# A change to a kernel

A Trainium2 kernel in raw Bass. Each change is traced through the code before it is run; then its result is given, and at the end why.

## The inputs

From the reference program:

~~~python
D_MODEL = 1024
BATCH = 1
SEQ = 256
DEPTH = 2
DEC_BATCH = 1
DEC_SEQ = 1024
PAST_LEN = 512
GRID_W = 64
HEAD_DIM = 64
NA_HEADS = 4
NA_KH = 8
NA_KW = 16
DIFF_HEADS = 4
DIFF_QK_DIM = 32
DIFF_V_DIM = 2 * DIFF_QK_DIM
FNET_GROUPS = 4
FNET_GROUP_DIM = 64
SWA_HEADS = 4
SWA_KV_HEADS = 2
SWA_WINDOW = 128
D_FF = 4 * D_MODEL
Q_BLOCK = 128
ROPE_BASE = 10000.0
NORM_EPS = 1e-6
NEG_INF = -1e30
NA_WIDTH = NA_HEADS * HEAD_DIM
DIFF_QK_WIDTH = DIFF_HEADS * 2 * DIFF_QK_DIM
DIFF_WIDTH = DIFF_HEADS * DIFF_V_DIM
FNET_WIDTH = FNET_GROUPS * FNET_GROUP_DIM
SWA_WIDTH = SWA_HEADS * HEAD_DIM
SWA_KV_WIDTH = SWA_KV_HEADS * HEAD_DIM
MIX_WIDTH = NA_WIDTH + DIFF_WIDTH + FNET_WIDTH + SWA_WIDTH
IN_WIDTH = 3 * NA_WIDTH + 2 * DIFF_QK_WIDTH + DIFF_WIDTH + FNET_WIDTH + SWA_WIDTH + 2 * SWA_KV_WIDTH
kernel_name = 'hybrid_diffusion_prefix_trunk_step'
~~~

The reference program's inputs, by name, type and shape:

~~~text
x_prompt: float32 [1, 256, 1024]
x_sample: float32 [1, 1024, 1024]
cache_na_k: float32 [1, 2, 512, 4, 64]
cache_na_v: float32 [1, 2, 512, 4, 64]
cache_diff_k: float32 [1, 2, 512, 4, 64]
cache_diff_v: float32 [1, 2, 512, 4, 64]
cache_swa_k: float32 [1, 2, 512, 2, 64]
cache_swa_v: float32 [1, 2, 512, 2, 64]
c: float32 [1, 1024]
c_ctx: float32 [1024]
w_ada: float32 [2, 1024, 6144]
b_ada: float32 [2, 6144]
norm1_g: float32 [2, 1024]
norm2_g: float32 [2, 1024]
w_in: float32 [2, 1024, 2304]
na_rpb: float32 [2, 4, 15, 31]
diff_lq1: float32 [2, 32]
diff_lk1: float32 [2, 32]
diff_lq2: float32 [2, 32]
diff_lk2: float32 [2, 32]
diff_subln_g: float32 [2, 64]
w_fourier: float32 [2, 256, 256]
swa_sink: float32 [2, 4]
w_out: float32 [2, 1024, 1024]
w_mlp1: float32 [2, 1024, 4096]
w_mlp2: float32 [2, 4096, 1024]
final_g: float32 [1024]
~~~

## The kernel

This version passes the check below. Parts that the changes do not touch are left out, as marked.

~~~python
import math
from contextlib import ExitStack
import numpy as np
import concourse.bass as bass
from concourse import mybir
F32 = mybir.dt.float32
F32R = mybir.dt.float32r
ALU = mybir.AluOpType
ACT = mybir.ActivationFunctionType
AX = mybir.AxisListType
P = 128
D = 1024
KT = D // P
SEQ, LAT, PAST, DEPTH = 256, 1024, 512, 2
TOK = LAT + SEQ
KEYS = LAT + PAST + SEQ
GRID_W, NA_KH, NA_KW = 64, 8, 16
ROWS = LAT // GRID_W
HD = 64
W_IN = 2304
D_FF = 4096
# ... lines 22 to 24 left out
CHUNKS = [(0, 512), (512, 512), (1024, 256)]
NCH = len(CHUNKS)
UW = 256
FS = float(32) ** -0.5
QS = float(HD) ** -0.5
NU_IN, NU_OUT, NB = W_IN // UW, D // UW, D_FF // UW
U_LAYER = NU_IN + NU_OUT + 2 * NB
IN_UNITS = [("t", "A", "q"), ("t", "A", "k"), ("n", "na_v", 0), ("t", "B", "q"), ("t", "B", "k"), ("n", "df_v", 256),
# ... lines 33 to 38 stand in the diff
    return min(max(t - 2, 0), ROWS // 2 - 5)
def constants():
    c = {}
    eye = np.eye(P, dtype=np.float32)
# ... lines 43 to 69 left out
    c["swa_mask_q"] = np.concatenate([prev, np.zeros((P, P)), nxt], 1).astype(np.float32)
    c["swa_mask_k"] = np.concatenate([nxt.T, np.zeros((P, P)), prev.T], 1).astype(np.float32)
    sel = np.zeros((2, P, P), np.float32)
    sel[0, 64, 64:] = 1.0
# ... lines 74 to 80 stand in the diff
    return {0: 0, 1: 1, 6: 3, 7: 4}.get(t, 2)
def attention_jobs():
# ... lines 83 to 123 left out
JOBS = attention_jobs()
# ... lines 125 to 135 left out
ROW_LEAD, PIECE_LEAD, HEAD_LEAD = 3, 5, 8
# ... lines 137 to 139 left out
        at = STEP0[j] - PIECE_LEAD
# ... lines 141 to 180 left out
GROUPS = in_groups()
for _u in range(NU_IN):
# ... lines 183 to 185 left out
_t = _r = _n = 0
# ... lines 187 to 235 left out
STRIPS = [[(8, 49, 0, 1, NA_KW), (0, 8, 0, 0, NA_KW), (57, 7, 48, 0, NA_KW)],
          [(7, 49, 0, 1, NA_KW), (0, 7, 1, 1, 8), (56, 8, 49, 1, 8), (0, 16, 0, 0, 8), (48, 16, 56, 0, 8)]]
# ... lines 238 to 271 left out
NORMS = 2 * DEPTH + 1
FT = KT * NCH
# ... lines 274 to 280 stand in the diff
    def sem(name):
        return ctx.enter_context(nc.semaphore(name))
# ... lines 283 to 286 left out
    W0 = H0 + 2 * KT * TOK * 4
    C0 = W0 + 3 * 16384 + 8192
    cur = {"c": C0}
    def at(name, shape, dt, off):
        size = 4 * int(np.prod(shape[1:]))
        assert off + size <= top, (name, off + size, top)
        return nc.alloc_sbuf_tensor_at(name, shape, dt, offset=off).ap(), off + size
    def put(name, shape, dt=F32):
        ap, cur["c"] = at(name, shape, dt, cur["c"])
        cur["c"] = -(-cur["c"] // 32) * 32
        return ap
    xT, _ = at("xT", [P, KT, TOK], F32, X0)
    h_hi, _ = at("h_hi", [P, KT, TOK], F32R, H0)
    h_lo, _ = at("h_lo", [P, KT, TOK], F32R, H0 + KT * TOK * 4)
    w_hi, w_lo = [], []
    for s in range(3):
        a, o = at(f"w_hi{s}", [P, 2048], F32R, W0 + s * 16384)
        b, _ = at(f"w_lo{s}", [P, 2048], F32R, o)
        w_hi.append(a)
        w_lo.append(b)
    stage, _ = at("stage", [P, 2048], F32, W0 + 3 * 16384)
    ident = put("ident", [P, P])
    ident_r = put("ident_r", [P, P], F32R)
# ... lines 310 to 316 stand in the diff
    fin_a = put("fin_a", [P, KT, 2])
    zero8 = put("zero8", [P, 8])
    eps_c = put("eps_c", [P, 1])
    cond = put("cond", [P, KT, 2])
    lam_v = put("lam_v", [P, 4, 32])
    lam_s = put("lam_s", [P, 8])
# ... lines 323 to 329 left out
    sq = [put(f"sq{i}", [P, 512]) for i in range(2)]
    xr = [put(f"xr{i}", [P, 512]) for i in range(2)]
    hf = [put(f"hf{i}", [P, 512]) for i in range(2)]
    std = put("std", [P, 512])
    rstd = [put(f"rstd{i}", [P, 512]) for i in range(2)]
    TMP2 = cur["c"]
# ... lines 336 to 342 left out
    rp1 = put("rp1", [P, 512])
# ... lines 344 to 356 left out
    ada_w = []
    off = H0
# ... lines 359 to 365 stand in the diff
    off = W0
    fc_n, off = at("fc_n", [P, TOK // P, 256], F32, off)
    dft_t = []
    for s in range(NR_DFT):
        a, off = at(f"dft_t{s}", [P, 2, 512], F32, off)
        dft_t.append(a)
    w_f, off = at("w_f", [P, 2, 256], F32, off)
    dft_ch, off = at("dft_ch", [P, 2, P], F32, off)
    g_cs, off = at("g_cs", [P, 2, 2, 256], F32, off)
    assert off <= W0 + 2 * 16384
    off = H0
# ... lines 377 to 385 left out
        a, off = at(f"prob{s}", [P, 512], F32, off)
# ... lines 387 to 390 left out
    off = W0
    na_q0, off = at("na_q0", [P, 5 * 640], F32, off)
    na_k = []
    for c in range(2):
        a, off = at(f"na_k{c}", [P, 6 * 512], F32, off)
        na_k.append(a)
    o_b, off = at("o_b", [P, 2, TOK], F32, off)
    o_ad, off = at("o_ad", [P, TOK], F32, off)
    sb = []
    for s in range(2):
        a, off = at(f"sb{s}", [P, 512], F32, off)
# ... lines 402 to 410 left out
    f_ab, _ = at("f_ab", [P, 4, 512], F32, cur["c"])
# ... lines 412 to 418 left out
    y_nat, _ = at("y_nat", [P, TOK // P, D], F32, W0)
    bank = ctx.enter_context(nc.psum_tensor("bank", [P, 8, 512], F32))
    def scratch(name, shape):
        return nc.dram_tensor(name, shape, F32).ap()
# ... lines 423 to 426 left out
    s_den, s_rden = scratch("s_den", [16, TOK]), scratch("s_rden", [16, TOK])
    s_ones = scratch("s_ones", [1, KEYS])
    s_toe = scratch("s_toe", [DEPTH, 4, 2, GRID_W, BR * GRID_W])
    toe_neg, toe_in = sem("toe_neg"), sem("toe_in")
# ... lines 431 to 441 stand in the diff
    stage_full, whi_rdy, wlo_rdy, w_used = sem("stage_full"), sem("whi_rdy"), sem("wlo_rdy"), sem("w_used")
    n_sq, n_squ, n_std, n_rs, n_t, n_f, n_hi, n_lo = (sem("n_sq"), sem("n_squ"), sem("n_std"), sem("n_rs"), sem("n_t"),
                                                      sem("n_f"), sem("n_hi"), sem("n_lo"))
# ... lines 445 to 451 left out
    cache_in = sem("cache_in")
# ... lines 453 to 470 left out
    lam_d, lam_e = sem("lam_d"), sem("lam_e")
# ... lines 472 to 482 left out
    def settle(e):
        e.sem_inc(seen, 1)
    def barrier(e, k):
        settle(e)
        e.drain().then_inc(phase, 1)
        e.wait_ge(phase, 5 * k)
        settle(e)
    SLOT_OUT = [2, 0, 1, 2]
    def unit_slot(n):
        if n < NU_IN:
            return n % 3
        if n < NU_IN + NU_OUT:
            return SLOT_OUT[n - NU_IN]
        b, down = divmod(n - NU_IN - NU_OUT, 2)
        return 2 if down else b % 2
# ... lines 498 to 509 left out
    def lo_unit(dve, l, n, slot):
        dve.wait_ge(whi_rdy, l * U_LAYER + n + 1)
        dve.tensor_tensor(w_lo[slot], stage, w_hi[slot].bitcast(F32), ALU.subtract).then_inc(wlo_rdy, 1)
# ... lines 513 to 519 left out
    w_ada_v = I["w_ada"].rearrange("l (k p) n -> l p k n", p=P)
    def norm_act(act, nn, x_at, final=None):
        def squares(c):
            c0, n = CHUNKS[c]
            x_at(act, c)
            for k in range(KT):
                i = (nn * NCH + c) * KT + k
                act.wait_ge(n_squ, i + 1)
                act.activation(sq[k % 2][:, :n], xT[:, k, c0:c0 + n], ACT.Square).then_inc(n_sq, 1)
            act.wait_ge(n_squ, (nn * NCH + c + 1) * KT + CREDIT)
            act.wait_ge(n_rs, nn * NCH + c + 1 + 1)
            act.activation(std[:, :n], bank[:, 6 + c % 2, :n], ACT.Sqrt, bias=eps_c, scale=1.0 / D).then_inc(n_std, 1)
        def upper(c):
            c0, n = CHUNKS[c]
            for k in range(KT):
                i = (nn * NCH + c) * KT + k
                act.wait_ge(n_f, i + 1 + CREDIT)
                act.activation(h_hi[:, k, c0:c0 + n], hf[k % 2][:, :n], ACT.Copy).then_inc(n_hi, 1)
        squares(0)
        for c in range(NCH):
            if c + 1 < NCH:
                squares(c + 1)
            if final:
# ... lines 543 to 548 stand in the diff
            i = (nn * NCH + c) * KT + k
            if k == 0:
                pe.wait_ge(n_std, nn * NCH + c + 1)
            pe.wait_ge(n_sq, i + 1)
            pe.matmul(bank[:, 6 + c % 2, :n], ones, sq[k % 2][:, :n], start=(k == 0),
                      stop=(k == KT - 1)).then_inc(n_squ, 1)
    def norm_dve(dve, nn, final=False):
        for c in range(NCH):
            c0, n = CHUNKS[c]
            q = nn * NCH + c
            dve.wait_ge(n_std, q + 1 + CREDIT)
            if c >= 2:
                dve.wait_ge(n_t, (q - 1) * KT)
            dve.reciprocal(rstd[c % 2][:, :n], std[:, :n]).then_inc(n_rs, 1)
            dve.wait_ge(n_rs, q + 1 + CREDIT)
            def lower(k):
                dve.wait_ge(n_hi, q * KT + k + 1 + CREDIT)
                dve.tensor_tensor(h_lo[:, k, c0:c0 + n], hf[k % 2][:, :n], h_hi[:, k, c0:c0 + n].bitcast(F32),
                                  ALU.subtract).then_inc(n_lo, 1)
            for k in range(KT):
                i = q * KT + k
                dve.wait_ge(n_f, i + 1)
                dve.tensor_tensor(xr[k % 2][:, :n], xT[:, k, c0:c0 + n], rstd[c % 2][:, :n], ALU.mult).then_inc(n_t, 1)
                if k and not final:
                    lower(k - 1)
            if not final:
                lower(KT - 1)
    def norm_pool(pool, nn, scale, shift, final=False):
        for c in range(NCH):
            n = CHUNKS[c][1]
            cd = 1 if c == 2 else 0
            for k in range(KT):
# ... lines 581 to 588 left out
                pool.tensor_scalar(hf[k % 2][:, :n], xr[k % 2][:, :n], scale(k, cd), shift(k, cd), ALU.mult,
                                   ALU.add).then_inc(n_f, 1)
# ... lines 591 to 593 left out
        return (min(t // 4, 2) + 1) * KT
# ... lines 595 to 619 stand in the diff
            sp.dma_start(lam_i, bass.AP(tensor=I["k_lam_init"].tensor, offset=l, ap=[[0, P], [1, 1]])
                         ).then_inc(small_in, 16)
            for i, nm in enumerate(("diff_lq1", "diff_lk1", "diff_lq2", "diff_lk2")):
                sp.dma_start(lam_v[:, i], bass.AP(tensor=I[nm].tensor, offset=l * 32, ap=[[0, P], [1, 32]])
                             ).then_inc(small_in, 16)
            sp.dma_start(sink_c, bass.AP(tensor=I["swa_sink"].tensor, offset=l * 4, ap=[[0, P], [1, 4]])
                         ).then_inc(small_in, 16)
            for hh in range(2):
# ... lines 628 to 633 stand in the diff
                if g["form"] != "n":
                    s = g["hi"] % 2
                    sp.wait_ge(zlo_rdy, l * NT + g["hi"] + 1)
                    what, kind, row = g["dst"]
                    dst = (s_q if what == "q" else s_k)[kind]
# ... lines 639 to 658 left out
            for g in GROUPS:
                if g["form"] == "cache":
                    if g["i"]:
# ... lines 662 to 670 stand in the diff
                        sp.wait_ge(n_lo, l * (2 * NCH * KT) + (NCH * KT + CREDIT))
# ... lines 672 to 674 left out
                    sp.dma_start(rope_t[r % 2], I["k_rope"][kd, :, :, g["c"] * 512:(g["c"] + 1) * 512].rearrange(
                        "s p n -> p s n")).then_inc(rope_in[r % 2], 16)
# ... lines 677 to 687 stand in the diff
                tab, cc = (I["k_dft_lat"], c0) if c < 2 else (I["k_dft_ctx"], 0)
# ... lines 689 to 779 left out
            for v in range(NV):
# ... lines 781 to 786 left out
                    load_values(v + 1)
# ... lines 788 to 795 stand in the diff
                        load_bias(hh, w)
# ... lines 797 to 849 left out
            def load_next_mods(b):
                if b:
                    sp.wait_ge(nx_mac, b * 2 * KT)
                else:
                    sp.wait_ge(n_lo, 2 * NCH * KT + CREDIT)
                    sp.dma_start(b_col, I["b_ada"][1].rearrange("(j p) -> p j", p=P)).then_inc(nx_in, 16)
                sp.dma_start(nx_w, w_ada_v[1, :, :, b * NX:(b + 1) * NX]).then_inc(nx_in, 16)
            for b in range(NB):
                load_up(b)
# ... lines 859 to 865 stand in the diff
            sp.dma_start(dst, y_nat[:, t]).then_inc(y_out, 16)
        sp.wait_ge(y_out, (TOK // P) * 16)
    SMALL0, SMALL = 0, 8
    @block.gpsimd
    def _(pool):
# ... lines 871 to 881 stand in the diff
                pool.wait_ge(zf_rdy, l * NR + r + 1)
                pool.wait_ge(rope_in[r % 2], l * R_USES[r % 2] * 16 + (r // 2 + 1) * 16)
                pool.wait_ge(zr_rdy, l * NR + r + 1)
                pool.tensor_tensor(rp2[r % 2], zf[r % 2], rope_t[r % 2][:, 0], ALU.mult).then_inc(rp_2, 1)
            for g in GROUPS:
                if g["i"] and GROUPS[g["i"] - 1]["form"] == "rope":
# ... lines 888 to 895 stand in the diff
                kind, h, half, _, _ = JOBS[v * NCH]
                o = slice(64 * (h % 2), 64 * (h % 2) + 64)
                raw = o_raw[v % 2][o]
                pool.wait_ge(rden_in, l * NV * 16 + (v + 1) * 16)
                if kind != "B":
                    done = sum(1 for p in PAIRS if p < v) * NCH
                    if done:
                        pool.wait_ge(ao_h, l * NAO + done)
                        pool.wait_ge(ao_l, l * NAO + done)
                    settle(pool)
                    pool.tensor_tensor(o_ad[o], raw, rden[o], ALU.mult).then_inc(o_mul, 1)
                elif half == 0:
                    pool.tensor_tensor(o_b[o, h // 2], raw, rden[o], ALU.mult).then_inc(o_mul, 1)
                else:
                    pool.wait_ge(o_mul, l * NV + v)
                    settle(pool)
                    pool.tensor_tensor(raw, raw, rden[o], ALU.mult).then_inc(o_diff, 1)
                    pool.wait_ge(o_diff, l * 4 + h + 1)
                    pool.tensor_tensor(o_b[o, h // 2], o_b[o, h // 2], raw, ALU.add).then_inc(o_mul, 1)
# ... lines 915 to 918 left out
            for u in range(NU_OUT):
                if u == 1:
                    pool.wait_ge(f_o, (l + 1) * NCH * 2)
                n = NU_IN + u
                hi_unit(pool, l, n, unit_slot(n), unit_prev(n))
            n = NU_IN + NU_OUT
# ... lines 925 to 930 stand in the diff
                    n_ = CHUNKS[c][1]
                    for m in range(2):
                        x = b * 6 + (c * 2 + m)
                        buf = (bb * 3 + c) % 2
                        pool.wait_ge(sqr_rdy, l * M_LAYER + x + 1 + CREDIT)
# ... lines 936 to 942 left out
                if not last:
                    u = NU_IN + NU_OUT + b * 2 + 3
                    hi_unit(pool, l, u, 2, u - 2)
            for i in range(NB // 2 - 1):
                for bb in range(2):
# ... lines 948 to 965 stand in the diff
            o, n, i, st, w = strip
            src = bass.AP(tensor=(I["na_rpb"] if r == 0 else I["na_rpb_rev"]).tensor,
                          offset=(l * 4 + h) * BR * BC + (i - o) + NA_KW - 1, ap=[[BC, BR], [st - 1, n], [1, w]])
# ... lines 969 to 987 stand in the diff
                if g["hi"] >= 2:
                    act.wait_ge(z_out[s], l * T_USES[s] * 32 + (g["hi"] // 2) * 32)
                act.activation(z_hi[s][:, :g["n"]], src[:, :g["n"]], ACT.Copy, scale=g.get("scale", 1.0)
                               if g["form"] != "rope" else 1.0).then_inc(zhi_rdy, 1)
            def evacuate(g):
                act.wait_ge(z_full, l * NG + g["i"] + 1)
                src = bank[:, g["i"] % 4]
                if g["form"] in ("t", "cache"):
                    upper(g, src)
                elif g["form"] == "rope":
                    r = g["ri"]
                    act.wait_ge(rp_full, l * NR + r + 1)
                    act.wait_ge(rp_2, l * NR + r + 1)
                    act.activation(zf[r % 2], src, ACT.Copy, scale=g["scale"]).then_inc(zf_rdy, 1)
                else:
                    s = g["ni"] % 2
                    if g["ni"] >= 2:
                        act.wait_ge(vn_out[s], l * N_BYTES[s] + g["stored_before"])
                    act.activation(vn[s], src[:, :UW], ACT.Copy).then_inc(vn_rdy, 1)
                if g["i"] and GROUPS[g["i"] - 1]["form"] == "rope":
# ... lines 1008 to 1025 stand in the diff
            def max_row(j):
                kind, _, _, c, v = JOBS[j]
                c0, n = CHUNKS[c]
                r, dst = (96, q1[v % 2]) if kind == "B" else (64, q2[v % 2])
                act.wait_ge(m_rowp, l * NJ + j + 1)
                act.activation(dst[r:r + 1, c0:c0 + n], bank[r:r + 1, 7, :n], ACT.Copy, scale=-1.0).then_inc(m_rdy, 1)
            def exponentials(j, i):
                kind = JOBS[j][0]
                _, _, n, tab = key_steps(kind, JOBS[j][3])[i]
# ... lines 1035 to 1114 left out
            for i in range(NB // 2 - 1):
                for bb in range(2):
# ... lines 1117 to 1123 stand in the diff
                i = c * KT + k
                act.wait_ge(y_full, i + 1 + CREDIT)
                act.activation(y_nat[:, 4 * c:4 * c + n // P, k * P:(k + 1) * P],
                               bank[:, i % 4, :n].rearrange("p (t f) -> p t f", f=P), ACT.Copy).then_inc(y_ev, 1)
        norm_act(act, 2 * DEPTH, lambda e, c: None, final=rows)
    @block.vector
    def _(dve):
        dve.sem_inc(n_rs, CREDIT)
        dve.sem_inc(n_lo, CREDIT)
        dve.sem_inc(wlo_rdy, 1)
        dve.sem_inc(rp_1, CREDIT)
        dve.sem_inc(zr_rdy, CREDIT)
        dve.sem_inc(q_free, CREDIT)
        dve.sem_inc(sqr_rdy, CREDIT)
# ... lines 1138 to 1144 stand in the diff
        dve.wait_ge(cond_d, 1)
        dve.reciprocal(cond_t[:, 2], cond_t[:, 1]).then_inc(cond_d, 1)
        dve.wait_ge(cond_d, 2)
        dve.tensor_tensor(cond, cond, cond_t[:, 2], ALU.mult).then_inc(cond_d, 1)
        for i in range(FT):
# ... lines 1150 to 1174 stand in the diff
                dve.wait_ge(zhi_rdy, l * NT + g["hi"] + 1)
                dve.scalar_tensor_tensor(out=z_lo[s][:, :n], in0=src[:, :n], scalar=scale, in1=z_hi[s][:, :n].bitcast(F32),
                                         op0=ALU.mult, op1=ALU.subtract).then_inc(zlo_rdy, 1)
            def evacuate(g):
                if g["form"] in ("t", "cache"):
                    lower(g, bank[:, g["i"] % 4], g.get("scale", 1.0))
                if g["i"] and GROUPS[g["i"] - 1]["form"] == "rope":
                    p = GROUPS[g["i"] - 1]
                    r = p["ri"]
                    dve.wait_ge(rp_full, l * NR + r + 1 + CREDIT)
                    dve.wait_ge(rope_in[r % 2], l * R_USES[r % 2] * 16 + (r // 2 + 1) * 16)
                    dve.tensor_tensor(rp1, bank[:, 4 + r % 2], rope_t[r % 2][:, 1], ALU.mult).then_inc(rp_1, 1)
                    dve.wait_ge(rp_1, l * NR + r + 1 + CREDIT)
# ... lines 1188 to 1203 stand in the diff
                dve.memset(vv[b][:, :, 64 * (1 - b):64 * (1 - b) + 64], 1.0)
# ... lines 1205 to 1207 left out
            dve.tensor_tensor(lam_s[:, 4:5], lam_s[:, 3:4], lam_s[:, 2:3], ALU.subtract).then_inc(lam_d, 1)
# ... lines 1209 to 1387 left out
            if l == 0:
                dve.wait_ge(nx_sum, NB)
# ... lines 1390 to 1430 stand in the diff
            return x, pe.matmul(out, a_lo, b_hi, start=False, stop=last)
        for l in range(DEPTH):
            def in_group(g):
                i = g["i"]
                if i >= 4:
# ... lines 1436 to 1440 left out
                    else:
                        pe.wait_ge(zlo_rdy, l * NT + p["hi"] + 1)
                out = bank[:, i % 4, :g["n"]]
                if g["form"] == "cache":
                    pe.wait_ge(cache_in, l * 80 + (i + 1) * 16)
                    for t in range(4):
                        mm = pe.transpose(out[:, t * P:(t + 1) * P], cache_n[:, t], ident)
                    mm.then_inc(z_full, 1)
                    return
                u = g["unit"]
                if g.get("first_of_unit"):
                    pe.wait_ge(wlo_rdy, l * U_LAYER + u + 1 + 1)
                s = unit_slot(u)
                for k in range(KT):
# ... lines 1455 to 1458 left out
                    else:
# ... lines 1460 to 1462 left out
                        x, mm = three(out, w_hi[s][:, w], w_lo[s][:, w], h_hi[:, k, t], h_lo[:, k, t], k == 0, k == KT - 1)
# ... lines 1464 to 1466 left out
            def swapped(g):
# ... lines 1468 to 1470 left out
                pe.matmul(bank[:, 4 + r % 2], swap[:, 0 if g["kind"] == "B" else 1], zf[r % 2], start=True, stop=True
# ... lines 1472 to 1488 stand in the diff
                kind, _, _, c, v = JOBS[j]
                t, _, key0, n, _ = row_pieces(kind, c)[p]
# ... lines 1491 to 1664 left out
                    next_mods()
# ... lines 1666 to 1672 stand in the diff
                pe.wait_ge(n_f, (2 * DEPTH * NCH + c) * KT + k + 1 + CREDIT)
                if i >= 4:
                    pe.wait_ge(y_ev, i - 3)
                for t in range(CHUNKS[c][1] // P):
                    mm = pe.transpose(bank[:, i % 4, t * P:(t + 1) * P], hf[k % 2][:, t * P:(t + 1) * P], ident)
# ... lines 1678 to 1696 left out
    I = {n: nc.dram_tensor("in_" + n, a.shape, F32, kind="ExternalInput").ap() for n, a in arrays.items()}
# ... lines 1698 to 1701 left out
~~~

## The check

Each version is built for the chip and then run in the instruction-level simulator with its race detector on. The run must end, and the outputs must be finite and agree with the reference within bounds. A version can fail by a data race, a semaphore race, a deadlock, NaN or inf, wrong values, a read of memory that it has not written, or a refusal by the build. The simulator fills memory that was never written with NaN and refuses most reads of bytes that still belong to an earlier tile.

## Change 1, to the kernel above

~~~diff
--- before.py
+++ after.py
@@ -33,6 +33,8 @@
             ("n", "fc", 512), ("t", "D", "q"), ("s", "D", "k")]
 BR, BC = 2 * NA_KH - 1, 2 * NA_KW - 1
 CREDIT = 2
+BIAS_ROW = 100
+NADA, NADA1 = 12, 4
 def row_window(r):
     return min(max(r - NA_KH // 2, 0), ROWS - NA_KH)
 def key_tile0(t):
@@ -74,7 +76,9 @@
     sel[1, 64, :64] = 1.0
     c["sink_rows"] = sel
     c["lam_init"] = np.array([0.8 - 0.6 * math.exp(-0.3 * l) for l in range(DEPTH)], np.float32)
-    c["pair"] = np.array([[1, 0], [0, 1], [1, 1]], np.float32)
+    pair = (i[:, None] % 32 == np.arange(2)[None, :]).astype(np.float32)
+    pair[BIAS_ROW] = 1.0
+    c["pair"] = pair
     return c
 CONST = constants()
 def na_pattern(t):
@@ -274,7 +278,16 @@
 PHASES = 2
 NX = 6 * D // NB
 NXB = NX // P
-TOE_DMAS = DEPTH * 4 * (len(STRIPS[0]) + len(STRIPS[1]))
+TOE_FIRST, TOE_SECOND = 4 * 3 * 2, 4 * 2
+TOE_DMAS = TOE_FIRST + TOE_SECOND
+U_GROUPS = [[g["i"] for g in GROUPS if g["unit"] == u] for u in range(NU_IN)]
+LOAD_AT = [{U_GROUPS[u][0]: u + 2 for u in range(NU_IN - 2)} for _ in range(DEPTH)]
+LO_AT = [{U_GROUPS[u][3]: u + 2 for u in range(NU_IN - 2)} for _ in range(DEPTH)]
+for _t, _u, _at in ((LOAD_AT, 3, U_GROUPS[1][4]), (LOAD_AT, 4, U_GROUPS[2][2]), (LO_AT, 2, U_GROUPS[1][3]),
+                    (LO_AT, 3, U_GROUPS[2][1]), (LO_AT, 4, U_GROUPS[2][7])):
+    _t[0] = {i: u for i, u in _t[0].items() if u != _u}
+    _t[0][_at] = _u
+ADA_AT = {U_GROUPS[0][0] + n - 4: n for n in range(NADA1 + 1, NADA)}
 def trunk(nc, I, O):
     ctx = ExitStack()
     ctx.enter_context(nc.allow_non_contiguous_dma(reason="small vectors are laid over the partitions"))
@@ -310,7 +323,7 @@
     ones = put("ones_sq", [P, P])
     headsum = put("headsum", [P, P])
     swap = put("swap", [P, 2, P])
-    pair = put("pair", [3, 2])
+    pair = put("pair", [P, 2])
     mods = [put(f"mods{l}", [P, 48, 2]) for l in range(DEPTH)]
     gains = put("gains", [P, 3, KT])
     mod_a = put("mod_a", [P, 2, KT, 2])
@@ -359,7 +372,8 @@
     for s in range(4):
         a, off = at(f"ada_w{s}", [P, KT, 512], F32, off)
         ada_w.append(a)
-    m_row, _ = at("m_row", [3, 4, 512], F32, off)
+    m_row, _ = at("m_row", [P, 4, 512], F32, TMP2 + 16384)
+    ada_h = [at(f"ada_h{i}", [P, KT // 2, 512], F32, W0 + 32768 + 8192 * i)[0] for i in range(2)]
     x_nat, off = at("x_nat", [P, TOK // P, D], F32, W0)
     cond_t, off = at("cond_t", [P, 3, KT, 2], F32, off)
     assert off <= W0 + 3 * 16384
@@ -431,11 +445,12 @@
     phase, ones_in = sem("phase"), sem("ones_in")
     seen = sem("seen")
     const_in = sem("const_in")
-    xin = sem("xin")
+    xin = [sem(f"xin{i}") for i in range(NCH)]
+    late_in, zeroed = sem("late_in"), sem("zeroed")
     cond_rdy, cond_e, cond_d = sem("cond_rdy"), sem("cond_e"), sem("cond_d")
     ada_in = [sem(f"ada_in{i}") for i in range(4)]
-    ada_rows, ada_copied, ada_used, ada_modp, ada_mods = (sem("ada_rows"), sem("ada_copied"), sem("ada_used"),
-                                                          sem("ada_modp"), sem("ada_mods"))
+    ada_rows, ada_copied, ada_cols, ada_mods = sem("ada_rows"), sem("ada_copied"), sem("ada_cols"), sem("ada_mods")
+    half_in, half_used = [sem(f"half_in{i}") for i in range(2)], [sem(f"half_used{i}") for i in range(2)]
     nx_in, nx_mac, nx_sum, nx_mods = sem("nx_in"), sem("nx_mac"), sem("nx_sum"), sem("nx_mods")
     xt_full, xt_free = sem("xt_full"), sem("xt_free")
     small_in, small_rdy, mod_rdy = sem("small_in"), sem("small_rdy"), sem("mod_rdy")
@@ -543,6 +558,54 @@
                 final(c)
             else:
                 upper(c)
+    def square_at(act, nn, c, x, k):
+        c0, n = CHUNKS[c]
+        i = (nn * NCH + c) * KT + x
+        act.wait_ge(n_squ, i + 1)
+        act.activation(sq[i % 2][:, :n], xT[:, k, c0:c0 + n], ACT.Square).then_inc(n_sq, 1)
+    def root(act, nn, c):
+        n = CHUNKS[c][1]
+        act.wait_ge(n_squ, (nn * NCH + c + 1) * KT + CREDIT)
+        act.wait_ge(n_rs, nn * NCH + c + 1 + 1)
+        act.activation(std[:, :n], bank[:, 6 + c % 2, :n], ACT.Sqrt, bias=eps_c, scale=1.0 / D).then_inc(n_std, 1)
+    def upper_norm(act, nn, c, k):
+        c0, n = CHUNKS[c]
+        act.wait_ge(n_f, (nn * NCH + c) * KT + k + 1 + CREDIT)
+        act.activation(h_hi[:, k, c0:c0 + n], hf[k % 2][:, :n], ACT.Copy).then_inc(n_hi, 1)
+    def sum_square(pe, nn, c, i):
+        n = CHUNKS[c][1]
+        x = (nn * NCH + c) * KT + i
+        if i == 0:
+            pe.wait_ge(n_std, nn * NCH + c + 1)
+        pe.wait_ge(n_sq, x + 1)
+        pe.matmul(bank[:, 6 + c % 2, :n], ones, sq[x % 2][:, :n], start=(i == 0), stop=(i == KT - 1)).then_inc(n_squ, 1)
+    def inverse_root(dve, nn, c):
+        n = CHUNKS[c][1]
+        q = nn * NCH + c
+        dve.wait_ge(n_std, q + 1 + CREDIT)
+        if c >= 2:
+            dve.wait_ge(n_t, (q - 1) * KT)
+        dve.reciprocal(rstd[c % 2][:, :n], std[:, :n]).then_inc(n_rs, 1)
+        dve.wait_ge(n_rs, q + 1 + CREDIT)
+    def scaled(dve, nn, c, k):
+        c0, n = CHUNKS[c]
+        dve.wait_ge(n_f, (nn * NCH + c) * KT + k + 1)
+        dve.tensor_tensor(xr[k % 2][:, :n], xT[:, k, c0:c0 + n], rstd[c % 2][:, :n], ALU.mult).then_inc(n_t, 1)
+    def lower_norm(dve, nn, c, k):
+        c0, n = CHUNKS[c]
+        dve.wait_ge(n_hi, (nn * NCH + c) * KT + k + 1 + CREDIT)
+        dve.tensor_tensor(h_lo[:, k, c0:c0 + n], hf[k % 2][:, :n], h_hi[:, k, c0:c0 + n].bitcast(F32),
+                          ALU.subtract).then_inc(n_lo, 1)
+    def shifted(pool, nn, c, k, scale, shift):
+        n = CHUNKS[c][1]
+        cd = 1 if c == 2 else 0
+        i = (nn * NCH + c) * KT + k
+        pool.wait_ge(n_t, i + 1)
+        pool.wait_ge(n_hi, i + 1)
+        pool.wait_ge(n_lo, i + 1)
+        settle(pool)
+        pool.tensor_scalar(hf[k % 2][:, :n], xr[k % 2][:, :n], scale(k, cd), shift(k, cd), ALU.mult, ALU.add
+                           ).then_inc(n_f, 1)
     def norm_pe(pe, nn, c):
         n = CHUNKS[c][1]
         for k in range(KT):
@@ -595,25 +658,32 @@
     block = ctx.enter_context(nc.Block())
     @block.sync
     def _(sp):
-        for dst, src in ((ident, I["k_ident"]), (ones, I["k_ones"][:, 0:P]), (headsum, I["k_headsum"]),
-                         (swap, I["k_swap"].rearrange("s p n -> p s n")), (pair, I["k_pair"]),
-                         (fin_a[:, :, 0], I["final_g"].rearrange("(k p) -> p k", p=P))):
+        for dst, src in ((ident, I["k_ident"]), (cond[:, :, 0], I["c"].rearrange("b (k p) -> p (b k)", p=P)),
+                         (cond[:, :, 1], I["c_ctx"].rearrange("(k p) -> p k", p=P)), (ones, I["k_ones"][:, 0:P]),
+                         (pair, I["k_pair"])):
             sp.dma_start(dst, src).then_inc(const_in, 16)
-        sp.dma_start(cond[:, :, 0], I["c"].rearrange("b (k p) -> p (b k)", p=P)).then_inc(const_in, 16)
-        sp.dma_start(cond[:, :, 1], I["c_ctx"].rearrange("(k p) -> p k", p=P)).then_inc(const_in, 16)
         for t in range(TOK // P):
             src = I["x_sample"][0, t * P:(t + 1) * P] if t < LAT // P else I["x_prompt"][0, t * P - LAT:(t + 1) * P - LAT]
-            sp.dma_start(x_nat[:, t], src).then_inc(xin, 16)
-        for n in range(12):
-            s = n % 4
-            if n >= 4:
-                sp.wait_ge(ada_used, n - 3)
-            sp.dma_start(ada_w[s], w_ada_v[0, :, :, n * 512:(n + 1) * 512]).then_inc(ada_in[s], 16)
-            sp.dma_start(m_row[2:3, s], I["b_ada"][0, n * 512:(n + 1) * 512].rearrange("(a n) -> a n", a=1)
-                         ).then_inc(ada_in[s], 16)
+            sp.dma_start(x_nat[:, t], src).then_inc(xin[t // 4], 16)
+        def load_bias_row(n, sm):
+            sp.dma_start(m_row[BIAS_ROW:BIAS_ROW + 1, n % 4], I["b_ada"][0, n * 512:(n + 1) * 512].rearrange("(a n) -> a n", a=1)
+                         ).then_inc(sm, 16)
+        def load_ada_half(n, x):
+            if n > NADA1:
+                sp.wait_ge(half_used[x], n - NADA1)
+            sp.dma_start(ada_h[x], w_ada_v[0, :, x * (KT // 2):(x + 1) * (KT // 2), n * 512:(n + 1) * 512]
+                         ).then_inc(half_in[x], 16)
+            if x == 0:
+                sp.wait_ge(ada_cols, n - 3)
+                load_bias_row(n, half_in[0])
+        sp.wait_ge(zeroed, 1)
+        for n in range(NADA1):
+            sp.dma_start(ada_w[n], w_ada_v[0, :, :, n * 512:(n + 1) * 512]).then_inc(ada_in[n], 16)
+            load_bias_row(n, ada_in[n])
+        for dst, src in ((headsum, I["k_headsum"]), (swap, I["k_swap"].rearrange("s p n -> p s n")),
+                         (fin_a[:, :, 0], I["final_g"].rearrange("(k p) -> p k", p=P))):
+            sp.dma_start(dst, src).then_inc(late_in, 16)
         sp.dma_start(s_ones, I["k_ones"][0:1, :]).then_inc(ones_in, 16)
-        sp.wait_ge(ones_in, 16)
-        barrier(sp, 1)
         for l in range(DEPTH):
             sp.dma_start(gains[:, 0], I["norm1_g"][l].rearrange("(k p) -> p k", p=P)).then_inc(small_in, 16)
             sp.dma_start(gains[:, 1], I["norm2_g"][l].rearrange("(k p) -> p k", p=P)).then_inc(small_in, 16)
@@ -628,6 +698,11 @@
                 sp.dma_start(sub_g[hh * 64:hh * 64 + 64, 0:1], I["diff_subln_g"][l].rearrange("(d a) -> d a", a=1)
                              ).then_inc(a_tab, 16)
             load_unit(sp, l, 0, w_in_v[l, :, :, 0:UW])
+            if l == 0:
+                sp.wait_ge(xt_full, FT)
+                sp.wait_ge(cond_d, 3)
+                load_ada_half(NADA1, 0)
+                load_ada_half(NADA1, 1)
             load_unit(sp, l, 1, w_in_v[l, :, :, UW:2 * UW])
             cache_src = {"A": I["cache_na_k"], "B": I["cache_diff_k"], "D": I["cache_swa_k"]}
             def store(g):
@@ -662,9 +737,12 @@
                         sp.wait_ge(z_full, l * NG + g["i"])
                     sp.dma_start(cache_n, cache_src[g["kind"]][0, l].rearrange("(t p) h d -> p t (h d)", p=P)[
                         :, :, g["row"]:g["row"] + P]).then_inc(cache_in, 16)
-                if g.get("first_of_unit") and g["unit"] + 2 < NU_IN:
-                    u = g["unit"] + 2
+                if g["i"] in LOAD_AT[l]:
+                    u = LOAD_AT[l][g["i"]]
                     load_unit(sp, l, u, w_in_v[l, :, :, u * UW:(u + 1) * UW])
+                if l == 0 and g["i"] in ADA_AT:
+                    load_ada_half(ADA_AT[g["i"]], 0)
+                    load_ada_half(ADA_AT[g["i"]], 1)
                 if g["form"] == "rope":
                     r = g["ri"]
                     if r == 0:
@@ -677,11 +755,13 @@
                 if g["i"] >= 1:
                     store(GROUPS[g["i"] - 1])
             store(GROUPS[-1])
+            if l == 0:
+                sp.wait_ge(ones_in, 16)
             for s in range(2):
                 sp.wait_ge(z_out[s], (l + 1) * T_USES[s] * 32)
                 settle(sp)
                 sp.wait_ge(vn_out[s], (l + 1) * N_BYTES[s])
-            barrier(sp, l * PHASES + 2)
+            barrier(sp, l * PHASES + 1)
             def load_dft(i):
                 c, kt = (i // 8, i % 8) if i < 16 else (2, i - 16)
                 c0, n = CHUNKS[c]
@@ -788,8 +868,7 @@
                 if v:
                     denominators_in(v - 1)
                 if v == 1:
-                    if l == 0:
-                        sp.wait_ge(toe_in, TOE_DMAS * 16)
+                    sp.wait_ge(toe_in, (l + 1) * TOE_DMAS * 16)
                     sp.wait_ge(b_init, l * 5 + 5)
                     settle(sp)
                     for hh, w in ((0, 0), (1, 0), (0, 1), (0, 2)):
@@ -859,7 +938,7 @@
                 load_down(b)
                 if l == 0:
                     load_next_mods(b)
-            barrier(sp, l * PHASES + 3)
+            barrier(sp, l * PHASES + 2)
         for t in range(TOK // P):
             sp.wait_ge(y_ev, y_ev_at(t))
             dst = O["y_sample"][0, t * P:(t + 1) * P] if t < LAT // P else O["y_prompt"][0, t * P - LAT:(t + 1) * P - LAT]
@@ -871,11 +950,12 @@
         pool.sem_inc(n_f, CREDIT)
         pool.sem_inc(mhi_rdy, CREDIT)
         pool.sem_inc(rp_2, CREDIT)
-        barrier(pool, 1)
         for l in range(DEPTH):
+            if l == 0:
+                pool.wait_ge(xt_full, FT)
             hi_unit(pool, l, 0, 0, None)
             hi_unit(pool, l, 1, 1, None)
-            pool.wait_ge(mod_rdy, l * 4 + 4)
+            pool.wait_ge(mod_rdy, l * 4 + 2)
             norm_pool(pool, l * 2, lambda k, cd: mod_a[:, 0, k, cd:cd + 1], lambda k, cd: mods[l][:, k, cd:cd + 1])
             def turned(g):
                 r = g["ri"]
@@ -888,8 +968,10 @@
                     turned(GROUPS[g["i"] - 1])
                 if g.get("first_of_unit") and g["unit"] + 2 < NU_IN:
                     u = g["unit"] + 2
+                    if l == 0 and u == 2:
+                        pool.wait_ge(half_used[1], NADA - NADA1)
                     hi_unit(pool, l, u, unit_slot(u), unit_prev(u))
-            barrier(pool, l * PHASES + 2)
+            barrier(pool, l * PHASES + 1)
             for tab in (na_q0, na_q1[0], na_q1[1], na_k[0], na_k[1]):
                 pool.memset(tab, NEG).then_inc(b_init, 1)
             def scale(v):
@@ -925,6 +1007,7 @@
             hi_unit(pool, l, n, unit_slot(n), NU_IN + 1)
             pool.wait_ge(q_full, l * Q_LAYER + NU_OUT * NCH * 2)
             hi_unit(pool, l, n + 1, unit_slot(n + 1), None)
+            pool.wait_ge(mod_rdy, l * 4 + 4)
             norm_pool(pool, l * 2 + 1, lambda k, cd: mod_a[:, 1, k, cd:cd + 1], lambda k, cd: mods[l][:, 24 + k, cd:cd + 1])
             def block_(b, bb, last):
                 for c in range(NCH):
@@ -948,18 +1031,15 @@
                     block_(i * 2 + bb, bb, False)
             for bb in range(2):
                 block_(NB - 2 + bb, bb, bb == 1)
-            barrier(pool, l * PHASES + 3)
+            barrier(pool, l * PHASES + 2)
+        pool.wait_ge(late_in, 3 * 16)
         norm_pool(pool, 2 * DEPTH, lambda k, cd: fin_a[:, k, 0:1], lambda k, cd: zero8[:, 0:1], final=True)
     @block.scalar
     def _(act):
-        act.sem_inc(ada_copied, CREDIT)
         act.sem_inc(n_std, CREDIT)
         act.sem_inc(n_hi, CREDIT)
         act.sem_inc(r_rdy, 4)
-        for l in range(DEPTH):
-            for h in range(0, 4):
-                act.dma_start(s_toe[l, h].rearrange("r c x -> (r c) x"), I["k_neg"]).then_inc(toe_neg, 16)
-        act.wait_ge(const_in, 8 * 16)
+        act.wait_ge(const_in, 5 * 16)
         act.activation(cond_t[:, 0], cond, ACT.Exp, scale=-1.0).then_inc(cond_e, 1)
         def expand(l, h, r, strip):
             row = BR * GRID_W
@@ -969,19 +1049,27 @@
             dst = bass.AP(tensor=s_toe.tensor, offset=((l * 4 + h) * 2 + r) * GRID_W * row + o * row + i,
                           ap=[[GRID_W, BR], [row + st, n], [1, w]])
             act.dma_start(dst, src).then_inc(toe_in, 16)
-        tables = [(l, h, r) for l in range(DEPTH) for h in range(4) for r in range(2)]
-        first = [(*t, x) for t in tables for x in STRIPS[t[2]][:3]]
-        second = [(*t, x) for t in tables for x in STRIPS[t[2]][3:]]
-        for q in range(12):
-            act.wait_ge(ada_rows, q + 1)
-            if q >= 4:
-                act.wait_ge(ada_used, q - 3)
-            act.activation(m_row[0:2, q % 4], bank[0:2, q % 2, :], ACT.Copy).then_inc(ada_copied, 1)
-            if q == 0:
-                act.wait_ge(toe_neg, DEPTH * 4 * 16)
-            for x in first[4 * q:4 * q + 4]:
-                expand(*x)
-        barrier(act, 1)
+        def copy_rows(n):
+            if n < NADA1:
+                act.wait_ge(ada_rows, n + 1)
+            else:
+                act.wait_ge(half_used[1], n - NADA1 + 1)
+                act.wait_ge(ada_cols, n - 3)
+            act.activation(m_row[0:98, n % 4], bank[0:98, 2 + n % 2 if n < NADA1 else 7, :], ACT.Copy).then_inc(ada_copied, 1)
+        for i in range(FT):
+            c, k = divmod(i, KT)
+            if c and k == 4:
+                root(act, 0, c - 1)
+            act.wait_ge(xt_free, i + 1)
+            square_at(act, 0, c, k, k)
+        for n in range(NADA1):
+            copy_rows(n)
+        for l in range(DEPTH):
+            for h in range(0, 4):
+                act.dma_start(s_toe[l, h].rearrange("r c x -> (r c) x"), I["k_neg"]).then_inc(toe_neg, 16)
+        for l in range(DEPTH):
+            first = [(l, h, r, x) for h in range(4) for r in range(2) for x in STRIPS[r][:3]]
+            second = [(l, h, 1, x) for h in range(4) for x in STRIPS[1][3:]]
         for l in range(DEPTH):
             def upper(g, src):
                 s = g["hi"] % 2
@@ -1008,18 +1096,34 @@
                     p = GROUPS[g["i"] - 1]
                     act.wait_ge(zr_rdy, l * NR + p["ri"] + 1 + CREDIT)
                     upper(p, zr[0])
-            for g in GROUPS[:5]:
-                evacuate(g)
-            norm_act(act, l * 2, lambda e, c: None)
+            if l == 0:
+                for c in range(NCH):
+                    for k in range(KT):
+                        upper_norm(act, 0, c, k)
+                        if c * KT + k < 10 and k % 2:
+                            evacuate(GROUPS[(c * KT + k) // 2])
+                    if c == 0:
+                        root(act, 0, 2)
+                        copy_rows(NADA1)
+            else:
+                for g in GROUPS[:5]:
+                    evacuate(g)
+                norm_act(act, l * 2, lambda e, c: None)
             for g in GROUPS[5:]:
                 evacuate(g)
-                if l == 0 and g.get("first_of_unit"):
-                    if g["unit"] == 0:
-                        act.wait_ge(toe_in, len(first) * 16)
-                    for x in second[4 * g["unit"]:4 * g["unit"] + 4]:
-                        expand(*x)
-            assert len(first) == 48 and len(second) <= 36
-            barrier(act, l * PHASES + 2)
+                if l == 0 and g["i"] - 1 in ADA_AT:
+                    copy_rows(ADA_AT[g["i"] - 1])
+                x = g["i"] - U_GROUPS[1][2]
+                if x == 0:
+                    act.wait_ge(toe_neg, DEPTH * 4 * 16)
+                if 0 <= x < len(first):
+                    expand(*first[x])
+                x -= len(first) + 8
+                if x == 0:
+                    act.wait_ge(toe_in, (l * TOE_DMAS + TOE_FIRST) * 16)
+                if 0 <= x < len(second):
+                    expand(*second[x])
+            barrier(act, l * PHASES + 1)
             act.wait_ge(lam_d, l * 5 + 2)
             act.activation(lam_s[:, 2:4], lam_s[:, 0:2], ACT.Exp).then_inc(lam_e, 1)
             act.wait_ge(a_init, l + 1)
@@ -1117,7 +1221,7 @@
                     block_(i * 2 + bb, bb)
             for bb in range(2):
                 block_(NB - 2 + bb, bb)
-            barrier(act, l * PHASES + 3)
+            barrier(act, l * PHASES + 2)
         def rows(c):
             n = CHUNKS[c][1]
             for k in range(KT):
@@ -1138,7 +1242,11 @@
         dve.sem_inc(mlo_rdy, CREDIT)
         dve.memset(eps_c, EPS)
         dve.memset(zero8, 0.0)
-        dve.wait_ge(const_in, 8 * 16)
+        dve.memset(m_row[96:P], 0.0)
+        for x in range(2):
+            mm = dve.memset(bank[:, 2 + x], 0.0)
+        mm.then_inc(zeroed, 1)
+        dve.wait_ge(const_in, 5 * 16)
         dve.tensor_copy(ident_r, ident).then_inc(identr_rdy, 1)
         dve.wait_ge(cond_e, 1)
         dve.tensor_scalar(cond_t[:, 1], cond_t[:, 0], 1.0, None, ALU.add).then_inc(cond_d, 1)
@@ -1150,25 +1258,31 @@
             c, k = divmod(i, KT)
             c0, n = CHUNKS[c]
             dve.wait_ge(xt_full, i + 1)
-            dve.tensor_copy(xT[:, k, c0:c0 + n], bank[:, 4 + i % 4, :n]).then_inc(xt_free, 1)
-        dve.wait_ge(ada_modp, 1)
-        dve.tensor_copy(mods[0].rearrange("p a b -> p (a b)"), bank[:, 3, 0:96]).then_inc(ada_mods, 1)
-        barrier(dve, 1)
+            dve.tensor_copy(xT[:, k, c0:c0 + n], bank[:, 4 + i % 2, :n]).then_inc(xt_free, 1)
+        inverse_root(dve, 0, 0)
+        inverse_root(dve, 0, 1)
+        lo_unit(dve, 0, 0, 0)
+        dve.wait_ge(ada_cols, NADA1)
+        dve.tensor_copy(mods[0].rearrange("p a b -> p (a b)")[:, 0:8 * NADA1], bank[:, 1, 0:8 * NADA1]).then_inc(ada_mods, 1)
         for l in range(DEPTH):
             dve.wait_ge(small_in, l * SMALL * 16 + (SMALL0 + SMALL) * 16)
             if l:
                 dve.wait_ge(nx_mods, 2)
             else:
                 dve.wait_ge(ada_mods, 1)
-            for w in range(2):
+            def scales(w):
                 for cd in range(2):
                     g0 = 8 * (3 * w + 1)
                     dve.scalar_tensor_tensor(out=mod_a[:, w, :, cd], in0=mods[l][:, g0:g0 + KT, cd], scalar=1.0,
                                              in1=gains[:, w], op0=ALU.add, op1=ALU.mult).then_inc(mod_rdy, 1)
-            dve.tensor_tensor_reduce(rp1[:, 0:32], lam_v[:, 0], lam_v[:, 1], 1.0, 0.0, ALU.mult, ALU.add,
-                                     lam_s[:, 0:1]).then_inc(lam_d, 1)
-            dve.tensor_tensor_reduce(rp1[:, 32:64], lam_v[:, 2], lam_v[:, 3], 1.0, 0.0, ALU.mult, ALU.add,
-                                     lam_s[:, 1:2]).then_inc(lam_d, 1)
+            scales(0)
+            if l:
+                scales(1)
+            def lambdas():
+                dve.tensor_tensor_reduce(rp1[:, 0:32], lam_v[:, 0], lam_v[:, 1], 1.0, 0.0, ALU.mult, ALU.add,
+                                         lam_s[:, 0:1]).then_inc(lam_d, 1)
+                dve.tensor_tensor_reduce(rp1[:, 32:64], lam_v[:, 2], lam_v[:, 3], 1.0, 0.0, ALU.mult, ALU.add,
+                                         lam_s[:, 1:2]).then_inc(lam_d, 1)
             def lower(g, src, scale):
                 s = g["hi"] % 2
                 n = g["n"]
@@ -1188,16 +1302,37 @@
                     dve.wait_ge(rp_2, l * NR + r + 1 + CREDIT)
                     dve.tensor_tensor(zr[0], rp1, rp2[r % 2], ALU.add).then_inc(zr_rdy, 1)
                     lower(p, zr[0], 1.0)
-                if g.get("fourth_of_unit") and g["unit"] + 2 < NU_IN:
-                    lo_unit(dve, l, g["unit"] + 2, unit_slot(g["unit"] + 2))
-            lo_unit(dve, l, 0, 0)
-            lo_unit(dve, l, 1, 1)
-            for g in GROUPS[:5]:
-                evacuate(g)
-            norm_dve(dve, l * 2)
+                if g["i"] in LO_AT[l]:
+                    lo_unit(dve, l, LO_AT[l][g["i"]], unit_slot(LO_AT[l][g["i"]]))
+            if l == 0:
+                for c in range(NCH):
+                    if c == 2:
+                        inverse_root(dve, 0, c)
+                    for k in range(KT):
+                        scaled(dve, 0, c, k)
+                        if k:
+                            lower_norm(dve, 0, c, k - 1)
+                        if c * KT + k < 10 and k % 2:
+                            evacuate(GROUPS[(c * KT + k) // 2])
+                    lower_norm(dve, 0, c, KT - 1)
+                    if c == 0:
+                        lo_unit(dve, l, 1, 1)
+            else:
+                lo_unit(dve, l, 0, 0)
+                lo_unit(dve, l, 1, 1)
+                for g in GROUPS[:5]:
+                    evacuate(g)
+                norm_dve(dve, l * 2)
+            lambdas()
             for g in GROUPS[5:]:
                 evacuate(g)
-            barrier(dve, l * PHASES + 2)
+                if l == 0 and g["i"] == U_GROUPS[2][5]:
+                    dve.wait_ge(ada_cols, NADA)
+                    dve.tensor_copy(mods[0].rearrange("p a b -> p (a b)")[:, 8 * NADA1:], bank[:, 6, 8 * NADA1:8 * NADA]
+                                    ).then_inc(ada_mods, 1)
+                    dve.wait_ge(ada_mods, 2)
+                    scales(1)
+            barrier(dve, l * PHASES + 1)
             for b in range(2):
                 dve.memset(q2[b][64:96].bitcast(F32), 0.0)
                 dve.memset(k2[b][64:96].bitcast(F32), 1.0)
@@ -1390,41 +1525,61 @@
                 for cd in range(2):
                     dve.tensor_tensor(mods[1][:, :, cd], bank[:, 7, 0:96].rearrange("p (j c) -> p j c", c=2)[:, :, cd], b_col,
                                       ALU.add).then_inc(nx_mods, 1)
-            barrier(dve, l * PHASES + 3)
+            barrier(dve, l * PHASES + 2)
         norm_dve(dve, 2 * DEPTH, final=True)
     @block.tensor
     def _(pe):
         pe.sem_inc(n_squ, CREDIT)
         pe.sem_inc(rp_full, CREDIT)
         pe.sem_inc(y_full, CREDIT)
-        pe.wait_ge(const_in, 8 * 16)
+        pe.wait_ge(const_in, 5 * 16)
         pe.wait_ge(identr_rdy, 1)
-        pe.wait_ge(xin, (TOK // P) * 16)
         for i in range(FT):
             c, k = divmod(i, KT)
-            if i >= 4:
-                pe.wait_ge(xt_free, i - 3)
             nt = CHUNKS[c][1] // P
+            if k == 0:
+                pe.wait_ge(xin[c], nt * 16)
+            if i >= 2:
+                pe.wait_ge(xt_free, i - 1)
             for t in range(nt):
-                mm = pe.transpose(bank[:, 4 + i % 4, t * P:(t + 1) * P], x_nat[:, 4 * c + t, k * P:(k + 1) * P], ident)
+                mm = pe.transpose(bank[:, 4 + i % 2, t * P:(t + 1) * P], x_nat[:, 4 * c + t, k * P:(k + 1) * P], ident)
             mm.then_inc(xt_full, 1)
+            if i >= 3:
+                sum_square(pe, 0, *divmod(i - 3, KT))
+        for i in range(FT - 3, FT):
+            sum_square(pe, 0, *divmod(i, KT))
         pe.wait_ge(cond_d, 3)
+        pe.wait_ge(zeroed, 1)
+        def cond_rows(n, k, bk, w):
+            g = 32 * (k % 4)
+            return pe.matmul(bank[g:g + 2, bk], cond[:, k], w, start=(k < 4), stop=(k >= 4))
         def columns(n):
-            pe.wait_ge(ada_copied, n + 1 + CREDIT)
+            pe.wait_ge(ada_copied, n + 1)
             for j in range(4):
                 x = (n * 4 + j) * 2
-                mm = pe.matmul(bank[:, 3, x:x + 2], m_row[0:3, n % 4, j * P:(j + 1) * P], pair, start=True, stop=True)
-            return mm
-        for n in range(12):
-            pe.wait_ge(ada_in[n % 4], (n // 4 + 1) * 32)
-            pe.wait_ge(ada_copied, n + 1)
+                mm = pe.matmul(bank[:, 1 if n < NADA1 else 6, x:x + 2], m_row[0:BIAS_ROW + 1, n % 4, j * P:(j + 1) * P],
+                               pair[0:BIAS_ROW + 1], start=True, stop=True)
+            mm.then_inc(ada_cols, 1)
+        for n in range(NADA1):
+            pe.wait_ge(ada_in[n], 32)
+            if n >= 2:
+                pe.wait_ge(ada_copied, n - 1)
             for k in range(KT):
-                mm = pe.matmul(bank[0:2, n % 2, :], cond[:, k], ada_w[n % 4][:, k], start=(k == 0), stop=(k == KT - 1))
+                mm = cond_rows(n, k, 2 + n % 2, ada_w[n][:, k])
             mm.then_inc(ada_rows, 1)
             if n:
-                columns(n - 1).then_inc(ada_used, 1)
-        columns(11).then_inc(ada_modp, 1)
-        barrier(pe, 1)
+                columns(n - 1)
+        columns(NADA1 - 1)
+        def ada_late(n):
+            if n > NADA1:
+                columns(n - 1)
+            else:
+                pe.wait_ge(n_std, NCH + CREDIT)
+            for x in range(2):
+                pe.wait_ge(half_in[x], (n - NADA1 + 1) * (32 if x == 0 else 16))
+                for k in range(KT // 2):
+                    mm = cond_rows(n, x * 4 + k, 7, ada_h[x][:, k])
+                mm.then_inc(half_used[x], 1)
         def three(out, a_hi, a_lo, b_hi, b_lo, first, last):
             x = pe.matmul(out, a_hi, b_hi, start=first, stop=False)
             pe.matmul(out, a_hi, b_lo, start=False, stop=False)
@@ -1472,17 +1627,25 @@
                           ).then_inc(rp_full, 1)
             for g in GROUPS[:5]:
                 in_group(g)
-            norm_pe(pe, l * 2, 0)
-            norm_pe(pe, l * 2, 1)
+            if l == 0:
+                ada_late(NADA1)
+                pe.wait_ge(late_in, 3 * 16)
+            else:
+                norm_pe(pe, l * 2, 0)
+                norm_pe(pe, l * 2, 1)
             for g in GROUPS[5:]:
+                if l == 0 and g["i"] - 2 in ADA_AT:
+                    ada_late(ADA_AT[g["i"] - 2])
+                if l == 0 and g["i"] == U_GROUPS[2][0]:
+                    columns(NADA - 1)
                 if g["unit"] == 0 and g["m"] == 0:
-                    if g["c"] == 1:
+                    if g["c"] == 1 and l:
                         norm_pe(pe, l * 2, 2)
                     pe.wait_ge(n_lo, (l * 2 * NCH + g["c"] + 1) * KT + CREDIT)
                 in_group(g)
                 if GROUPS[g["i"] - 1]["form"] == "rope":
                     swapped(GROUPS[g["i"] - 1])
-            barrier(pe, l * PHASES + 2)
+            barrier(pe, l * PHASES + 1)
             pe.wait_ge(a_init, l + 1)
             pe.wait_ge(a_tab, l * 80 + 80)
             def piece(j, p):
@@ -1666,7 +1829,7 @@
             for i in range(NB // 2):
                 for bb in range(2):
                     block_(i * 2 + bb, bb)
-            barrier(pe, l * PHASES + 3)
+            barrier(pe, l * PHASES + 2)
         def rows(c):
             for k in range(KT):
                 i = c * KT + k
~~~

### Trace

1. The diff, in order.
   - Constants: BIAS_ROW 100, NADA 12, NADA1 4. `pair` becomes [P, 2]. New tables LOAD_AT, LO_AT, ADA_AT.
   - Buffers: `m_row` becomes [P, 4, 512] at TMP2+16384. `ada_h` is two 8192-byte tiles at W0+32768 and W0+40960.
   - Semaphores: `xin` per chunk, `late_in`, `zeroed`, `ada_cols`, `half_in`, `half_used`. `ada_used` and `ada_modp` go.
   - Norm helpers per step (`square_at`, `root`, `sum_square` and others).
   - SP: early loads, ada halves, barrier 1 removed. Pool: waits on xt_full, `mod_rdy` split 2 and 4.
   - ACT: squares beside transposes, `copy_rows`, `expand` moved. DVE: memsets of banks 2 and 3, mods copied from bank 1, later bank 6.
   - PE: transposes over banks 4 and 5, sums in 6 and 7, rows in 2 and 3, columns in 1, late rows in 7 and late columns in 6.

2. Does the new contraction give the right modulation? `cond_rows` writes rows g and g+1 for g = 0, 32, 64, 96, `start=(k < 4)`. The Trainium skill's PSUM page says that a starting matmul clears bits per bank and per 32-partition quadrant, so k=0..3 open four quadrants independently and k=4..7 add. ACT copies rows 0..97; rows between come from `dve.memset(bank[:, 2 + x], 0.0)`, and PE waits `zeroed`. `columns` reads 101 rows: 98 and 99 are zero from `dve.memset(m_row[96:P], 0.0)`, row 100 is the bias. `pair` is one at row%32 == 0 or 1 and at row 100. The sums are right. For late blocks bank 7 has no memset, but chunk 1's ones-matmul filled all 128 rows and 512 columns with finite values, which meet zeros in `pair`.

3. Can the interleaved squares lock up? ACT at i=20 runs `root(act, 0, 1)`, waiting n_rs ≥ 3, so DVE's `inverse_root` 0, which follows all 24 copies. PE at i=22 does sum 19, whose square precedes that root; at i=23 it transposes and raises xt_full to 24 before sum 20. DVE copies, then raises n_rs to 3. The root also needs n_squ ≥ 18, sums 0..15. It proceeds. `root` 2 needs n_rs ≥ 4 and follows chunk 0's uppers, and PE's `ada_late(4)` waits n_std ≥ 5 after groups 0..4. No cycle appears.

4. Are reused SBUF bytes free? `x_nat` spans W0..W0+40960 and `cond_t` follows. `ada_h[0]` covers the end of x_nat and `ada_h[1]` covers cond_t; SP waits xt_full 24 and cond_d 3 first. Pool's `hi_unit` 0 waits xt_full 24, and DVE's `lo_unit` follows whi_rdy. `ada_w` lies under h_hi and h_lo; the first `upper_norm` needs n_f, which needs mod_rdy 2, ada_mods 1 and ada_cols 4, after PE's last read. What else lies at TMP2+16384 is in lines left out, so no claim is made for `m_row`'s neighbours.

5. Late halves. Block n: half_in[0] gets 32 (weights and bias), half_in[1] gets 16. `load_ada_half` reloads only after half_used n-4. PE's `columns(n-1)` waits ada_copied n before bank 7 is overwritten. Slot 2's `hi_unit` for unit 2 waits `half_used[1]` at 8, that is blocks 4..11. The bias row waits ada_cols n-3, which frees slot n%4. These close.

6. The removed barrier 1 also ordered PSUM between the setup and the first groups. Which banks cross now? Early columns land in bank 1, columns 0..31. DVE reads them: `dve.wait_ge(ada_cols, NADA1)` then `dve.tensor_copy(mods[0]..., bank[:, 1, 0:8 * NADA1]).then_inc(ada_mods, 1)`. PE runs `columns(NADA1 - 1)` and goes straight to `in_group` for GROUPS[:5]. `out = bank[:, i % 4, ...]`, so group 1 transposes into all of bank 1. Banks 2 and 3 are closed by `columns(3)`, which waits ada_copied 4. For bank 1, does PE learn that DVE has read it?

7. Waits on PE before group 1: the evacuation waits sit under `if i >= 4`, so none at i=1; as a cache group it waits `cache_in` ≥ 32. That count needs SP's second cache DMA, after `sp.wait_ge(z_full, 1)`, which PE's own group 0 supplies. Before it SP has waited xt_full 24, cond_d 3 and ada_cols 1, then `load_unit` 1. The inner waits of `load_unit` are left out; a reuse of `stage` would rest on unit 0's whi_rdy and wlo_rdy, and DVE's `lo_unit(dve, 0, 0, 0)` stands before the mods copy, so it does not cover it.

8. Could `store` close it? `store(GROUPS[0])` waits zlo_rdy 1, which follows the mods copy on DVE. But the loop body issues the cache DMA first and calls `store(GROUPS[g["i"] - 1])` at the end, so at i=1 the DMA leaves before that store. Only group 2's DMA comes after it. `ada_mods` is waited on by DVE alone, and mod_rdy by Pool alone; PE meets that chain through n_lo, after groups 0..4.

9. So DVE's read of bank 1 and PE's write of bank 1 by group 1 have no ordering edge. In time, the copy of 32 columns probably finishes before the second cache DMA lands, so values would likely survive. The PSUM page warns that a TensorE write beside a VectorE read in one bank and quadrant raises an error and that guarding by semaphore per bank is needed.

10. Remaining places. Bank 6: late columns follow n_std 5, so all roots have read it. Bank 6's late read follows ada_cols 12. `xin` counts 64, 64, 32 match four, four and two tiles. toe counts: 24 first and 8 second per layer give 32, as SP's `(l + 1) * TOE_DMAS * 16` expects.

11. Weighing: the modulation's arithmetic, the counts and progress hold. The one open place is bank 1, where the mods copy lost the barrier and no later wait restores it before group 1. A detector that judges by ordering reports it on any schedule. The forecast is a data race on PSUM bank 1; residual doubt lies in the unseen `load_unit` and in a detector that judges by timing alone.

Verdict before the run: it fails with a data race (chance of passing: 27 in 100).

### Result

The version failed with a data race.

~~~text
PsumBankConflict: PSUM bank conflict (core 0): PE WRITE(bank) and the earlier DVE READ(bank) both use PSUM bank 1, partitions 0-31, and nothing orders them: the earlier instruction is DVE instruction #37 and engine PE is only synchronized with DVE instructions through #36.
Prior Instruction I-9082 : DVE TensorCopy wait:S[ada_cols]>=4 out=[dt.float32@mods0_65_set:[[96, 128], [1, 32]]] in=[dt.float32@bank_set+512:[[4096, 128], [1, 32]]]  update:S[ada_mods]++1
Current Instruction I-17015 :  PE Matmult wait:S[cache_in]>=32 out=[dt.float32@bank_set+512:[[4096, 128], [1, 128]]] in=[dt.float32@ident_59_set:[[128, 128], [1, 128]], dt.float32@cache_n_95_set:[[512, 128], [1, 128]]] start_tensor_calc=True stop_tensor_calc=True is_transpose=True tile_size=(128, 128) tile_position=(0, 0) 
~~~

## Trying a fix

Step 9 of the trace found it. DVE #37, waiting `ada_cols` ≥ 4, is the `mods[0]` copy out of bank 1; the PE write waiting `cache_in` ≥ 32 is group 1. PE needs that copy's own increment, `ada_mods` 1, before the groups.

~~~diff
--- before.py
+++ after.py
@@ -1571,4 +1571,5 @@
                 columns(n - 1)
         columns(NADA1 - 1)
+        pe.wait_ge(ada_mods, 1)
         def ada_late(n):
             if n > NADA1:
~~~

The wait orders every group after DVE #37. DVE reaches it from PE's finished sums and columns, ACT's two roots and Pool's unit 0, none needing a group, so no cycle appears. The second `ada_mods` increment follows the first on DVE. Banks 2 to 7 have their own edges. Doubt remains about later faults that this one hid, likely in left-out buffers beside `m_row` or in `load_unit`. Chance of passing: 70 in 100.

The patched version failed with a data race.

~~~text
RaceCondition: Single-core race (core 0)
WRITE(rp1_98) without proper synchronization with prior op READ(hf0_82) which is DVE instruction #93, but this WRITE is only synchronized with DVE instructions through #92.
Prior Instruction I-9196 : DVE TensorTensor wait:S[n_hi]>=25 out=[dt.float32r@h_lo_51_set+8704:[[10240, 128], [1, 256]]] in=[dt.float32@hf0_82_set:[[512, 128], [1, 256]], dt.float32@h_hi_50_set+8704:[[10240, 128], [1, 256]]] op=AluOpType.subtract  update:S[n_lo]++1
Current Instruction I-9199 : DVE TENSOR_TENSOR_REDUCE out=[dt.float32@rp1_98_set:[[512, 128], [1, 32]], dt.float32@lam_s_74_set:[[8, 128], [1, 1]]] in=[dt.float32@lam_v_73_set:[[128, 128], [1, 32]], dt.float32@lam_v_73_set+32:[[128, 128], [1, 32]], 0, 1] isa_opcode=174 verify=True op_name=TENSOR_TENSOR_REDUCE rd1_en=True subdim=0 shape=CustomDveShape.TTSS imm2=0.0 row=1 perf_max=0 stateful=False 
~~~

### A second try, on top of the first

The first try closed its fault: the bank 1 message is gone, and another that it hid shows. DVE #93 waits `n_hi` ≥ 25 = 16 + 6 + 1 + 2, so it is `lower_norm(dve, 0, 2, 6)`, reading `hf0`. After `lower_norm` for k = 7, `lambdas()` writes `rp1[:, 0:32]`, which by the message overlaps `hf0`. DVE's last wait, for `n_hi` 26, follows `scaled` for k = 7, likely #92, but not the two last subtractions. The change set it off by moving the lambda products behind the norm; program order alone does not make a completed read. The repair waits for all 24 subtractions of the layer's first norm: `n_lo` at 26, and 48 more in layer 1, where `norm_dve` ends alike. One wait before the call serves both layers.

~~~diff
--- before.py
+++ after.py
@@ -1324,4 +1324,5 @@
                     evacuate(g)
                 norm_dve(dve, l * 2)
+            dve.wait_ge(n_lo, (l * 2 * NCH + NCH) * KT + CREDIT)
             lambdas()
             for g in GROUPS[5:]:
~~~

The count is 2 + 24 in layer 0 and 2 + 48 + 24 in layer 1, all raised by DVE itself before the wait, so it cannot lock up. The reads of `hf0` and `hf1` are then complete, and ACT's and Pool's accesses come before `n_hi` 26. Later rope writes of `rp1` follow PE groups that wait on DVE work after `lambdas()`. The doubt is `m_row`, whose neighbours at TMP2 + 16384 are left out. Chance of passing: 70 in 100.

The patched version passed the check.

The run confirms that both races are gone; the patched version was not run on a chip. Each wait cures its own fault, and nothing of the change is taken back. The first stands before all groups though group 1 is the first of them to write bank 1, so group 0's overlap with the DVE copy is given up; `pe.wait_ge(ada_mods, 1)` could stand ahead of group 1 alone. No run tested the `n_lo` wait's layer 1 use alone. That `rp1` shares bytes with `hf0` is known from the message only, since the lines that set the offset of `rp1` are left out. The order of the later rope writes rests in part on left-out lines of `in_group`, and the run showed no race there.

## Why change 1 failed

For PSUM the rule comes from the first message: accesses of PE and DVE to one bank in the same 32-partition quadrant need an ordering edge, and a PE increment that lets DVE start reading gives PE no edge back. The passing kernel had `barrier(dve, 1)` after the mods copy and `barrier(pe, 1)` before the groups.

On a chip nothing holds PE back in the failing version either. The Trainium skill's PSUM page says that a same-bank, same-quadrant overlap raises PSUM_COLLISION and corrupts reads. Whether the two would overlap in time was not run.

The second rule comes from the second message: a write over bytes that an earlier DVE instruction reads needs a wait covering that read, and on the same engine a wait or an explicit drain. Before the change the lambda products preceded the norm, and Pool's writes of `hf` read `xr`, which DVE writes after them; the waits of `norm_pool` for it are left out.

The trace in hindsight. The forecast was right. Steps 6 to 8 decided it: bank 1, the removed barrier, and the cache DMA issued before `store(GROUPS[0])`.

Step 8 is false in "PE meets that chain through n_lo, after groups 0..4": PE meets it as early as group 2, whose `cache_in` ≥ 48 needs the DMA that SP issues after `store(GROUPS[0])`, hence after zlo_rdy 1, which DVE raises after the mods copy. That still comes after group 1, so the finding stands.

Step 11 is false in "The one open place is bank 1": the first try's run showed a second, `rp1` over `hf0`. The trace noted other moved work but did not follow `lambdas()` to its place behind the norm.

Step 7 assumed that group 1 is a cache group, which the first message bears out by its `cache_in` wait. Its edge "through #36" reaches `lo_unit`, likely by way of `load_unit`, and not the copy. Step 4 left `m_row`'s neighbours open; the patched version passed with no race there, though the lines remain unseen.

To carry over. When a change removes an all-engine barrier between setup and main work, take each PSUM bank that another engine reads or writes in setup, and find the wait by which PE learns of its last access before PE's first write there in the same quadrant. A PE increment that started the read gives no edge back. When a change moves work behind other work, check also which buffers may share bytes: a compute instruction's write needs a wait for the last compute reads there, and on its own engine a wait or an explicit drain.
